# A change to a kernel

A Trainium2 kernel in raw Bass. Each change is traced through the code before it is run; then its result is given, and at the end why.

## The inputs

From the reference program:

~~~python
D_MODEL = 1024
BATCH = 1
SEQ = 512
DEPTH = 1
SSD_EXPAND = 2
D_SSD = SSD_EXPAND * D_MODEL
SSD_HEADDIM = 64
SSD_HEADS = D_SSD // SSD_HEADDIM
SSD_GROUPS = 8
SSD_STATE = 128
SSD_CONV = 4
SSD_CHUNK = 128
D_XBC = D_SSD + 2 * SSD_GROUPS * SSD_STATE
POOL_WINDOWS = (2, 4, 8, 16)
POOL_GROUPS = len(POOL_WINDOWS)
D_POOL = D_MODEL
POOL_GDIM = D_POOL // POOL_GROUPS
N_BRANCHES = 2
SPLIT_OFFSETS = (D_SSD, D_SSD + D_XBC, D_SSD + D_XBC + SSD_HEADS, D_SSD + D_XBC + SSD_HEADS + D_POOL)
D_IN_PROJ = D_SSD + D_XBC + SSD_HEADS + D_POOL + N_BRANCHES * D_MODEL
N_EXPERTS = 64
TOP_K = 8
N_EXPERT_GROUPS = 8
EXPERTS_PER_GROUP = N_EXPERTS // N_EXPERT_GROUPS
TOPK_GROUPS = 4
D_EXPERT = 256
D_SHARED = 256
ROUTED_SCALE = 2.5
MOE_BLOCK = 128
N_ADA = 6
EPS = 1e-6
DEPTH_2 = 2
N_A = DEPTH_2 // 2
N_B = DEPTH_2 - N_A
PLE_DIM = 256
RWKV_HEAD = 64
RWKV_HEADS = D_MODEL // RWKV_HEAD
DECAY_LORA = 64
ICLR_LORA = 64
GN_EPS = 64e-5
DIFF_HEAD = 64
ROPE_DIMS = DIFF_HEAD // 4
def setup_inputs(seed=0):
    out = dict(first_inputs(seed))
    for name, value in second_inputs(seed + 1).items():
        if name != "x":
            out[name + "_2"] = value
    return out
def setup_inputs(seed=0):
    import zlib
    import numpy as np
    out = dict(_drawn_inputs(seed))
    spreads = {}
    factors = {'D_skip': 3.647,
     'ssd_norm_g': 2.738,
     'pool_scale': 2.736,
     'norm_post_2': 3.162,
     'a_lnx_g_2': 3.975,
     'a_lnx_b_2': 2.958,
     'kv_norm_2': 3.965,
     'b_subln_2': 7.096,
     'ple_norm_2': 3.332}
    for name, (base, spread) in spreads.items():
        noise = np.random.default_rng([zlib.crc32(name.encode()), seed]).standard_normal(out[name].shape)
        drawn = base * np.exp(spread * noise) if base else spread * noise
        out[name] = jnp.asarray(drawn.astype(out[name].dtype))
    for name, factor in factors.items():
        out[name] = (out[name] * factor).astype(out[name].dtype)
    return out
~~~

## The kernel

This version passes the check below. Parts that the changes do not touch are left out, as marked.

~~~python
import numpy as np
import concourse.bass as bass
from concourse import mybir
F32 = mybir.dt.float32
I32 = mybir.dt.int32
ALU = mybir.AluOpType
ACT = mybir.ActivationFunctionType
AX = mybir.AxisListType
ds = bass.ds
P, T, D, KD, NT = 128, 512, 1024, 8, 4
HEAD = 64
E_ALL, F_E = 64, 256
# ... lines 13 to 22 left out
    def tick(self, *key):
        self.n += self.by
        if key:
            assert key not in self.named, (self.name, key)
            self.named[key] = self.n
        return self.sem, self.by
    def at(self, *key):
        if key not in self.named and key not in self.known:
            self.book.setdefault("unknown", set()).add((self.name, key))
        return self.sem, self.named.get(key, self.known.get(key, 1))
# ... lines 33 to 44 left out
FIRST = 4096
class Turns(Signal):
    first = FIRST
    def at(self, key, i):
        return self.sem, self.first + self.named.get((key,), self.known.get((key,), self.by)) + i * self.known.get("all", self.by)
# ... lines 50 to 55 left out
def const_table():
# ... lines 57 to 80 left out
    turn = np.zeros((P, P))
# ... lines 82 to 117 left out
class Weights:
    N = 6
    def __init__(self, K):
        self.K, self.next = K, 0
# ... lines 122 to 129 left out
    def tick(self, i):
        return self.arrived[i % self.N].tick(i)
# ... lines 132 to 145 left out
        self.psum = nc.alloc_psum_tensor("psum_all", [P, 8, 512], F32)
# ... lines 147 to 187 left out
    def c(self, name):
        a, n = CONST_COLS[name]
        return self.consts[:, a:a + n]
# ... lines 191 to 193 left out
    def bank(self, b, signal, *key):
        if self.held[b] is not None:
            s, k = self.held[b]
            self.nc.tensor.wait_ge(*s.at(*k))
        self.held[b] = signal, key
        return self.psum[:, b, :]
    def unit(self, n, signal, *key):
        before = dict.fromkeys(self.held[b] for b in (2 * n, 2 * n + 1))
        for earlier in before:
            if earlier is not None:
                s, k = earlier
                self.nc.tensor.wait_ge(*s.at(*k))
        self.held[2 * n] = self.held[2 * n + 1] = signal, key
# ... lines 207 to 216 left out
def column_terms(w, j, src, rows=KD):
# ... lines 218 to 220 left out
        last = K.nc.tensor.transpose(out, a, K.c("ident")[0:a.shape[0], 0:a.shape[0]])
# ... lines 222 to 231 left out
def pe_added_sum(K, q, name, last, added=None):
# ... lines 233 to 240 left out
def dve_add_square(K, q, name, k, added=None):
# ... lines 242 to 260 left out
    K.nc.scalar.add_instruction(mybir.InstLoadActFuncSet(act_func_set_id=LN_AND_EXP, name=K.nc.get_next_instruction_name(),
                                                         engine=mybir.EngineType.Activation))
def act_rstd(K, q, name, table=True):
# ... lines 264 to 288 left out
    K.eps_here = q.dve.at("eps")
    act_rstd(K, q, "mix")
def dve_ada(K, q, s, i, after=None):
# ... lines 292 to 311 left out
        at = 32 * (k % 4)
        ins = pe.matmul(K.psum[at:at + 32, b, 0:256], K.c_act[:, k:k + 1].to_broadcast([P, 32]), w[:, k, :],
                        start=k < 4, stop=k >= 4)
# ... lines 315 to 320 left out
    dve.tensor_scalar(K.ada[s % 2][:, :], K.psum[:, 4 + s % 2, 0:256], 1.0 / 32, None, ALU.mult).then_inc(*q.dve.tick("rows", s))
# ... lines 322 to 324 left out
    for half in range(2):
        ins = pe.matmul(K.psum[:, 6, 2 * s + half:2 * s + half + 1], acc[:, half * P:half * P + P], K.c("ones")[:, 0:1],
                        start=True, stop=True)
# ... lines 328 to 384 left out
        at = K.big_at
        self.W, self.cs_all = K.carve(4, NT, P), K.carve(4, T)
        self.ytok, self.t1 = K.carve(NT, 256), K.carve(NT, 256)
        self.rows = K.big[0:32, at:at + 12 * T].rearrange("p (a b) -> p a b", b=T)
# ... lines 389 to 398 left out
        ins = pe.matmul(K.psum[0:32, 4, :], wt[:, k, :], K.u[:, k, :], start=k == 0, stop=k == KD - 1)
# ... lines 400 to 475 left out
        dve.tensor_scalar(diag[:, c, :], K.c("ident")[0:32, 0:32], e1[:, (c + 1) * P - 1:(c + 1) * P], None, ALU.mult) \
# ... lines 477 to 621 left out
        act.activation(X.nss, X.ss, ACT.Ln, scale=1.0 / 256, bias=K.eps[:, 0:1]).then_inc(*q.act.tick())
        act.wait_ge(*q.act.now())
        act.activation(X.nss, X.nss, ACT.Exp, scale=-0.5).then_inc(*q.act.tick("rstd", b))
# ... lines 625 to 646 left out
def ssd_dve(K, X, q, it):
# ... lines 648 to 687 left out
    if b >= 0:
        merge = lambda a: a.rearrange("p a b -> p (a b)")
        for i in range(2):
            two = slice(2 * i, 2 * i + 2)
# ... lines 692 to 739 left out
def rows_dve(K, q, key, R, src_read=None):
# ... lines 741 to 760 left out
        ins = pe.matmul(out, w[:, k, :], x[:, k, :], start=first and k == 0, stop=k == n - 1, skip_group_check=not first)
# ... lines 762 to 780 left out
def seven_pe(K, q, n, R, key, B, Z, r1_read, between=None):
# ... lines 782 to 834 left out
        at = self.spare_at = K.big_at
# ... lines 836 to 839 left out
        K.big_at = at
# ... lines 841 to 871 left out
        at = CONST_COLS[f"inv{win}"][0]
# ... lines 873 to 917 left out
        self.K, self.w0 = K, w0
        K.big_at = X.spare_at
# ... lines 920 to 937 left out
    def unit(self, n):
        K, loads = self.K, self.loads_of(n)
        if n < self.OUTER:
            return Columns(K.W.tile(loads[0], 16, P), K.W.tile(loads[1], 16, P), self.wide[n % 2])
        if (n - self.OUTER) % 3 == 2:
            w = K.W.tile(loads[0], KD, 256)
            return Columns(w[:, :, 0:P], w[:, :, P:2 * P], self.narrow[n % 2])
        w = two_tiles(K, loads[0], KD, P)
        return Columns(w[:, 0], w[:, 1], self.narrow[n % 2])
# ... lines 947 to 970 left out
        rows, key, r1_read = C.mixed_rows, "mixed", (q.dve, "pool", n)
    else:
        rows, key, r1_read = C.u_rows, "u", (q.act, "c11", n)
# ... lines 974 to 1081 left out
class Embedding:
    FIRST = 3
    N = KD - FIRST
# ... lines 1085 to 1156 left out
def blocks():
    alone = lambda r: [(r, 0, 0, 128)]
    two = lambda r, s: [(r, 0, 0, 64), (s, 0, 64, 128)]
    most = lambda r, s: [(r, 0, 0, 96), (s, 0, 96, 128)]
    more = lambda r, s, t: [(r, 128, 0, 32), (s, 128, 32, 64), (t, 0, 64, 128)]
    for j in range(4):
        yield from (alone(8 + 4 * j), most(24 + 2 * j, 56 + 2 * j), two(36 + 5 * j, 37 + 5 * j), most(25 + 2 * j, 57 + 2 * j))
        yield from (alone(2 * j), alone(2 * j + 1), more(2 * j, 2 * j + 1, 32 + j))
        yield from (alone(9 + 4 * j), two(38 + 5 * j, 39 + 5 * j))
        if j % 2:
            yield two(35 + 5 * j, 40 + 5 * j)
        yield from (alone(10 + 4 * j), alone(11 + 4 * j))
# ... lines 1169 to 1239 left out
        for half in range(2):
# ... lines 1241 to 1250 left out
        ins = pe.matmul(K.psum[half(k % 2), 5, :], wt[:, k, :], K.u[:, k, :], start=k < 2, stop=k >= KD - 2)
# ... lines 1252 to 1255 left out
        ins = pe.matmul(K.psum[:, 4, t * E_ALL:(t + 1) * E_ALL], tile(K.sq[0], t), K.c("eye64"), start=True, stop=True)
# ... lines 1257 to 1268 left out
        for half in range(2):
# ... lines 1270 to 1272 left out
def router_dve(K, X, q, before):
    dve, G = K.nc.vector, 8
# ... lines 1275 to 1371 left out
        ins = pe.matmul(K.psum[:, 5, t * E_ALL:(t + 1) * E_ALL], tile(X.chosenT, t), X.swap[e], start=True, stop=True)
    ins.then_inc(*q.pe.tick("mine"))
    for t in range(NT):
        ins = pe.matmul(K.psum[:, 6, t * E_ALL:(t + 1) * E_ALL], tile(X.scoreT, t), X.swap[e], start=True, stop=True)
# ... lines 1376 to 1447 left out
    dve, info, rows, parts = K.nc.vector, X.info[b % X.TURN], K.rows[b % X.TURN], BLOCKS[b]
# ... lines 1449 to 1451 left out
    dve.tensor_copy(info[:, 0:2 + len(parts)], K.psum[:, 7, 0:2 + len(parts)]).then_inc(*q.dve.tick("rows", b))
# ... lines 1453 to 1476 left out
def turn_pe(K, X, q, e):
    pe, x = K.nc.tensor, X.x_rows[e % X.AHEAD]
    pe.wait_ge(*K.gathered[e % X.AHEAD].at(e))
    for half in range(2):
        K.bank(5 + half, q.act, "turn", e, half)
        transposes(K, [(tile(K.psum[:, 5 + half, :], j), x[:, (4 * half + j) * P:(4 * half + j + 1) * P]) for j in range(4)]) \
            .then_inc(*q.pe.tick("turn", e, half))
def turn_act(K, X, q, e):
# ... lines 1485 to 1487 left out
    for half in range(2):
        act.wait_ge(*q.pe.at("turn", e, half))
        act.activation(xT[:, 4 * half:4 * half + 4, :].rearrange("p a b -> p (a b)"), K.psum[:, 5 + half, :], ACT.Copy) \
            .then_inc(*q.act.tick("turn", e, half))
# ... lines 1492 to 1496 left out
def gate_up_pe(K, X, q, b):
    pe, xT, bank = K.nc.tensor, X.xT[b % 2], b % 2
    pe.wait_ge(*q.act.at("turn", b, 1))
# ... lines 1500 to 1538 left out
    for half in range(2):
# ... lines 1540 to 1545 left out
def y_act(K, X, q, e):
# ... lines 1547 to 1552 left out
    act.activation(X.y[e % len(X.y)][:, 0:512], K.psum[:, 2, :], ACT.Copy).then_inc(*q.act.tick("y", e))
# ... lines 1554 to 1566 left out
    pool, y, rows, parts = K.nc.gpsimd, X.y[e % len(X.y)], K.rows[e % X.TURN], BLOCKS[e]
# ... lines 1568 to 1577 left out
    pool.indirect_dma_start(K.total_rows, bass.IndirectOffsetOnAxis(ap=rows[:, n:n + 1], axis=0), y, None,
                            bounds_check=T - 1, oob_is_err=False, compute_op=ALU.add).then_inc(*K.added.tick(e))
    for i in range(1, len(parts)):
        pool.wait_ge(*(K.added_other.now() if K.added_other.n else K.cleared.at("all_in")))
        pool.indirect_dma_start(K.other_rows, bass.IndirectOffsetOnAxis(ap=rows[:, 2 + i:3 + i], axis=0), y, None,
                                bounds_check=T - 1, oob_is_err=False, compute_op=ALU.add) \
# ... lines 1584 to 1611 left out
        for half in range(2):
# ... lines 1613 to 1640 left out
        for half in range(2):
# ... lines 1642 to 1707 left out
def extra_dve_choose(K, X, q, i):
# ... lines 1709 to 1721 left out
    tt(X.tmp4, X.far, X.hot.unsqueeze(1).to_broadcast([P, NT, E_ALL]), ALU.mult).then_inc(*q.dve.tick())
# ... lines 1723 to 1725 left out
    tt(X.tmp4, X.weight, X.hot.unsqueeze(1).to_broadcast([P, NT, E_ALL]), ALU.mult).then_inc(*q.dve.tick())
# ... lines 1727 to 1732 left out
    dve.tensor_copy(X.rhs[0][:, :, 2:3], X.wx.unsqueeze(2)).then_inc(*q.dve.tick("select"))
def extra_dve(K, X, q, i):
    dve, info, rows = K.nc.vector, X.info[0], K.rows[0]
# ... lines 1736 to 1753 left out
def extra_pe(K, X, q, i):
# ... lines 1755 to 1759 left out
    for half in range(2):
        transposes(K, [(tile(K.psum[:, 5 + half, :], j), x[:, (4 * half + j) * P:(4 * half + j + 1) * P]) for j in range(4)]) \
            .then_inc(*q.pe.tick(f"turn{half}"))
    pe.wait_ge(*q.act.at("turn", i))
# ... lines 1764 to 1773 left out
    for half in range(2):
        ins = products(pe, K.psum[:, 2 + half, :],
                       [(X.hidT[0][:, j, :], tiles(2, 2, D)[:, j, half * 512:half * 512 + 512]) for j in range(2)])
    ins.then_inc(*q.pe.tick("down"))
def extra_act(K, X, q, i):
    act = K.nc.scalar
    for half in range(2):
        act.wait_ge(*q.pe.at(f"turn{half}", i))
        act.activation(X.xT[0][:, 4 * half:4 * half + 4, :].rearrange("p a b -> p (a b)"), K.psum[:, 5 + half, :], ACT.Copy) \
            .then_inc(*q.act.tick(*(("turn",) if half else ())))
# ... lines 1784 to 1786 left out
    act.activation(X.y[0][:, 0:512], K.psum[:, 2, :], ACT.Copy).then_inc(*q.act.tick("y"))
def extra_pool(K, X, q, i):
    pool, rows = K.nc.gpsimd, K.rows[0]
    pool.wait_ge(*q.dve.at("rows", i))
    pool.sem_inc(K.waits_alone, 1)
    pool.indirect_dma_start(X.x_rows[0], None, K.u_rows, bass.IndirectOffsetOnAxis(ap=rows[:, 0:1], axis=0)) \
# ... lines 1793 to 1797 left out
    pool.indirect_dma_start(K.total_rows, bass.IndirectOffsetOnAxis(ap=rows[:, 1:2], axis=0), X.y[0], None,
                            compute_op=ALU.add).then_inc(*K.turn_added.tick("added"))
# ... lines 1800 to 1860 left out
    pe, rows = K.nc.tensor, slice(32 * (k % 4), 32 * (k % 4) + 32)
# ... lines 1862 to 1945 left out
        self.rows = {c: Rows(self.mix[c], extras[n]) for c, n in ((R_, 0), (K_, 1), (V_, 0))}
        self.p1, self.p5 = K.sq_both[:, 0:HALF], K.sq_both[:, HALF:T]
        self.sets = [Seven(K, (0, 1, 2)), Seven(K, (3, 4, 5))]
def inputs_sp(K, A, w0):
# ... lines 1950 to 1955 left out
    K.nc.sync.dma_start(K.W.slots[i % K.W.N][0:HEAD, 0:D], A["a_w2_2"][0]).then_inc(*K.W.arrived[i % K.W.N].tick())
    K.nc.sync.dma_start(K.W.slots[i % K.W.N][HEAD:P, 0:D], A["a_a2_2"][0]).then_inc(*K.W.tick(i))
# ... lines 1958 to 1964 left out
        ins = pe.matmul(K.psum[:, j % 4, :], K.W.tile(w, KD, 256)[:, k, j % 2 * P:(j % 2 + 1) * P], X.mix[c][:, k, :],
                        start=k == 0, stop=k == KD - 1)
# ... lines 1967 to 2027 left out
def inputs_act(K, A, X, q, before, w0, scratch, XP, qp):
# ... lines 2029 to 2042 left out
    def seven(n):
# ... lines 2044 to 2051 left out
        act.activation(X.out[i % 4][:, 0:HALF], Z.r1, ACT.Copy).then_inc(*q.act.tick("c11", n))
# ... lines 2053 to 2071 left out
    at = CONST_COLS["scan64"][0]
    act.dma_start(XP.scan, A["shape_consts"][:, at:at + T]).then_inc(*K.scan_in.tick("scan64"))
    for j in range(2):
        evict(G_, j, j % 4, ACT.Silu)
    ln_and_exp(K)
    pair_act(K, XP, qp, 0)
    for j in range(2, 4):
        evict(G_, j, j % 4, ACT.Silu)
    ln_and_exp(K)
    ln_act(K, XP, qp, 0)
    length_act(K, XP, qp, 0)
    expm_act(K, XP, qp, 0)
# ... lines 2084 to 2156 left out
EARLY_LOADS = 3
class Pairs:
# ... lines 2159 to 2165 stand in the diff
        self.ins, self.gate = [K.carve(5, T) for _ in range(2)], [K.carve(T) for _ in range(2)]
        self.scan, self.one_minus = K.carve(T), K.carve(KD)
        self.L, self.Em, self.Ep, self.En, self.kk, self.kk2, self.rl, self.k2 = (K.carve(T) for _ in range(8))
        self.be, self.ka, self.TaT = K.carve(T), K.carve(T), K.carve(T)
        self.alrh = [K.carve(NT, 2, P) for _ in range(2)]
        self.rkr = [K.carve(T) for _ in range(3)]
        self.alt, self.Wv, self.WX = blocks(), blocks(), blocks()
        self.vt, self.kat, self.bet = two(), two(), two()
        self.St, self.SP = K.carve(HEAD), K.carve(HEAD)
        self.ends = [K.carve(T // HEAD) for _ in range(2)]
        slots = [K.W.slots[(K.W.next + EARLY_LOADS + n) % K.W.N] for n in range(3)]
# ... lines 2177 to 2184 stand in the diff
UNIT = {"y": 2, "T16": 0, "G16": 1, "A16": 1, "G32": 0, "T32": 1, "A32": 0, "TaT": 1, "Wv": 0, "C2": 1, "C1": 0, "MT": 1,
        "WX": 0, "NT": 1, "N": 0, "MT2": 1, "M2": 0, "P": 1, "NT3": 0, "Q": 1, "X": 0}
TOKENS_BANK = {"tv": 7, "tka": 7, "tal": 7, "tbe": 0}
def outside(p):
    return not 0 <= p < KD
def half(r):
    return slice(HEAD * r, HEAD * (r + 1))
def chunk(a, c):
    return a[:, HEAD * c:HEAD * (c + 1)]
def al_rh(X, p, c):
    half_of, slot, u = place(c, 0)
    return X.alrh[p % 2][:, 2 * u + slot, :, HEAD * half_of:HEAD * (half_of + 1)]
def place(c, layout):
    u, tile_bit, half_bit = c // 4, c // 2 % 2, c % 2
    return (tile_bit, half_bit, u) if layout == 0 else (half_bit, tile_bit, u)
def block(slot, u, h):
    return 4 * slot + 2 * u + h
def unit(K, name):
    return K.psum[:, 2 * UNIT[name]:2 * UNIT[name] + 2, 0:256]
def in_unit(K, name, rows, slot, u, h):
    return K.psum[rows, 2 * UNIT[name] + slot, P * u + HEAD * h:P * u + HEAD * h + HEAD]
def two_slots(a):
    return a.rearrange("p (s b) n -> p s (b n)", s=2)
def tokens_pe(K, q, p, name, srcs):
    b = TOKENS_BANK[name]
# ... lines 2210 to 2233 stand in the diff
        for slot in range(2):
            for r, h in ((0, 0), (1, 1), (0, 1), (1, 0)):
# ... lines 2236 to 2278 left out
        r, slot, u = place(c, 1)
        at = 256 * slot + P * u
        ins = pe.matmul(K.psum[half(r), b + h, at:at + P], chunk(X.ka, c)[half(h)], al_rh(X, p, c)[half(h)],
                        start=True, stop=True)
    ins.then_inc(*q.pe.tick("C2", p))
def MT_pe(K, X, q, p):
    if outside(p):
        return
    pe, b = K.nc.tensor, 2 * UNIT["MT"]
# ... lines 2288 to 2290 left out
    for c, h in quarters(0):
        r, slot, u = place(c, 0)
        at = P * slot + HEAD * u
        ins = pe.matmul(K.psum[half(r), b + h, at:at + HEAD], al_rh(X, p, c)[half(h), 0], chunk(X.be, c)[half(h)],
                        start=True, stop=True)
    ins.then_inc(*q.pe.tick("MT", p))
def N_pe(K, X, q, p):
    if outside(p):
# ... lines 2299 to 2398 stand in the diff
        r, slot, u = place(c, 0)
        at = P * u + HEAD * slot
# ... lines 2401 to 2422 stand in the diff
    r, slot, u = place(c, 1)
    pe, n, rows = K.nc.tensor, p % 2, half(r)
    if c == 0:
        for name in ("tv read", "tka read", "tbe read"):
            pe.wait_ge(*q.act.at(name, p))
    pe.wait_ge(*q.dve.at("nU", p, c))
    K.bank(6, q.dve, "S", p, c + 1)
# ... lines 2430 to 2434 left out
        ins = pe.matmul(K.psum[half(h), 6, 0:HEAD], X.kat[n][rows, i, :], X.vt[n][rows, i, :], start=False, stop=True)
    ins.then_inc(*q.pe.tick("to S", p, c))
def inside_pe(K, X, q, p):
    if outside(p):
        return
    pe, n = K.nc.tensor, p % 2
    pe.wait_ge(*q.act.at("tv read", p))
    for name in ("qb", "qk"):
        pe.wait_ge(*q.dve.at(name, p))
    pe.wait_ge(*q.dve.at("nU", p, 7))
    K.unit(UNIT["y"], q.dve, "y", p)
    for u in range(2):
        for h in range(2):
            for slot, r in ((0, 0), (1, 1), (1, 0), (0, 1)):
                i = block(slot, u, h)
                pe.matmul(in_unit(K, "y", half(slot), r, u, h), X.qb[n][half(r), i, :], X.nU[n][half(r), i, :],
                          start=True, stop=False)
            for slot, r in ((0, 0), (1, 1), (1, 0), (0, 1)):
                i = block(slot, u, h)
                ins = pe.matmul(in_unit(K, "y", half(slot), r, u, h), X.qk[n][half(r), i, :], X.vt[n][half(r), i, :],
                                start=False, stop=True)
    ins.then_inc(*q.pe.tick("y", p))
def turn_y_pe(K, X, q, p):
    if outside(p):
# ... lines 2459 to 2470 stand in the diff
        return
    K.nc.tensor.wait_ge(*q.act.at("yf", p))
# ... lines 2473 to 2486 left out
def bonus_pe(K, X, q, p):
    if outside(p):
        return
    K.nc.tensor.wait_ge(*q.dve.at("rk", p))
# ... lines 2491 to 2499 stand in the diff
    mean_pe(K, X, q, s - 2)
    early.pe(s == KD + 1, 2)
# ... lines 2502 to 2549 left out
def take_act(K, q, p, name, dst):
    act = K.nc.scalar
    act.wait_ge(*q.pe.at(name, p))
    act.activation(two_slots(dst), unit(K, name), ACT.Copy).then_inc(*q.act.tick(name + " read", p))
def take_tokens_act(K, q, p, name, dst):
    act = K.nc.scalar
    act.wait_ge(*q.pe.at(name, p))
    act.activation(dst, K.psum[:, TOKENS_BANK[name], :].rearrange("p (b n) -> p b n", n=HEAD), ACT.Copy) \
        .then_inc(*q.act.tick(name + " read", p))
# ... lines 2559 to 2564 left out
def tka_act(K, X, q, p):
    if outside(p):
        return
    if p >= 2:
        K.nc.scalar.wait_ge(*q.pe.at("to S", p - 2, 6))
    take_tokens_act(K, q, p, "tka", X.kat[p % 2])
def tbe_act(K, X, q, p):
    if outside(p):
        return
    if p >= 2:
        K.nc.scalar.wait_ge(*q.pe.at("to S", p - 2, 6))
    take_tokens_act(K, q, p, "tbe", X.bet[p % 2])
def tal_act(K, X, q, p):
    if outside(p):
        return
    if p >= 1:
        K.nc.scalar.wait_ge(*q.pe.at("TaT", p - 1))
    take_tokens_act(K, q, p, "tal", X.alt)
def N_act(K, X, q, p):
    if outside(p):
        return
    if p >= 1:
        K.nc.scalar.wait_ge(*q.pe.at("Q", p - 1))
# ... lines 2588 to 2594 left out
def M2_act(K, X, q, p):
# ... lines 2596 to 2599 left out
    K.nc.scalar.wait_ge(*q.dve.at("A1", p))
# ... lines 2601 to 2607 left out
def P_act(K, X, q, p):
    if outside(p):
        return
    for name in ("MT2", "M2"):
        K.nc.scalar.wait_ge(*q.pe.at(name, p))
    take_act(K, q, p, "P", X.N)
def Q_act(K, X, q, p):
    if outside(p):
# ... lines 2616 to 2623 stand in the diff
    if p >= 1:
        for name in ("Wv", "TaT"):
            K.nc.scalar.wait_ge(*q.pe.at(name, p - 1))
    take_act(K, q, p, "X", X.X)
# ... lines 2628 to 2651 stand in the diff
    if p >= 1:
        K.nc.scalar.wait_ge(*q.pe.at("Wv", p - 1))
    take_act(K, q, p, "WX", X.WX)
def Wv_act(K, X, q, p):
    if outside(p):
        return
    if p >= 1:
        K.nc.scalar.wait_ge(*q.dve.at("nU", p - 1, 7))
    take_act(K, q, p, "Wv", X.Wv)
def TaT_act(K, X, q, p):
# ... lines 2662 to 2664 left out
    if p >= 1:
        act.wait_ge(*q.pe.at("from S", p - 1, 7))
    act.wait_ge(*q.pe.at("TaT", p))
    act.activation(X.TaT.rearrange("p (u t n) -> p t u n", t=2, n=P),
                   unit(K, "TaT").rearrange("p t (u n) -> p t u n", n=P), ACT.Copy) \
        .then_inc(*q.act.tick("TaT read", p))
def kk_act(K, X, q, p):
# ... lines 2672 to 2678 left out
    act.activation(X.kk, X.ins[p % 2][:, K_IN, :], ACT.Copy, scale=K.col("a_k_k_2", p)).then_inc(*q.act.tick("kk", p))
def kk2_act(K, X, q, p):
# ... lines 2681 to 2687 left out
def rate_act(K, X, q, p):
# ... lines 2689 to 2698 left out
def expp_act(K, X, q, p):
# ... lines 2700 to 2707 left out
def expn_act(K, X, q, p):
# ... lines 2709 to 2730 left out
def length_act(K, X, q, p):
    if outside(p):
        return
# ... lines 2734 to 2739 stand in the diff
    act = K.nc.scalar
    act.wait_ge(*q.pe.at("turn y", p))
    if p >= 1:
        act.wait_ge(*q.pe.at("var", p - 1))
    act.activation(X.yf, K.psum[:, 7, :], ACT.Copy).then_inc(*q.act.tick("yf", p))
# ... lines 2745 to 2770 left out
def pair_act(K, X, q, s):
    T32_act(K, X, q, s - 2)
    if s != 1:
# ... lines 2774 to 2779 stand in the diff
    tv_act(K, X, q, s - 1)
    kk2_act(K, X, q, s)
    WX_act(K, X, q, s - 1)
    kk_act(K, X, q, s)
    NT_act(K, X, q, s - 1)
    N_act(K, X, q, s - 1)
    MT2_act(K, X, q, s - 1)
    M2_act(K, X, q, s - 1)
    tal_act(K, X, q, s - 1)
    expn_act(K, X, q, s)
    rate_act(K, X, q, s)
    P_act(K, X, q, s - 1)
# ... lines 2792 to 2803 stand in the diff
def mask_dve(K, X, q, p, key, dst, mask, src):
    dve = K.nc.vector
    dve.tensor_tensor(heads_first(dst), src, K.c(mask).unsqueeze(1).unsqueeze(1).to_broadcast([P, 2, NT, HEAD]), ALU.mult) \
# ... lines 2807 to 2815 left out
def of_MT(K, q, p):
    K.nc.vector.wait_ge(*q.pe.at("MT", p))
    return unit(K, "MT").rearrange("p h (t n) -> p h t n", n=HEAD)
def M_dve(K, X, q, p):
# ... lines 2820 to 2826 stand in the diff
        return
    if p >= 2:
        K.nc.vector.wait_ge(*q.pe.at("y", p - 2))
    mask_dve(K, X, q, p, "qb", X.qb[p % 2], "upeq64", of_C1(K, q, p, 1))
def ak_dve(K, X, q, p):
    if outside(p):
        return
    if p >= 1:
        K.nc.vector.wait_ge(*q.pe.at("WX", p - 1))
# ... lines 2836 to 2841 left out
    mask_dve(K, X, q, p, "qk", X.qk[p % 2], "upeq64", of_C2(K, q, p, 1))
def MT_dve(K, X, q, p):
# ... lines 2844 to 2850 stand in the diff
        return
    if p >= 1:
        K.nc.vector.wait_ge(*q.pe.at("G16", p - 1))
    mask_dve(K, X, q, p, "O16", X.O16, "neg_off16", of_MT(K, q, p))
def O32_dve(K, X, q, p):
    if outside(p):
        return
    if p >= 1:
        K.nc.vector.wait_ge(*q.pe.at("G32", p - 1))
    mask_dve(K, X, q, p, "O32", X.O32, "neg_off32", of_MT(K, q, p))
def with_eye_dve(K, X, q, p, name, dst, src):
    K.nc.vector.tensor_tensor(dst, src, K.c("eye64").unsqueeze(1).to_broadcast([P, 8, HEAD]), ALU.add).then_inc(*q.dve.tick(name, p))
def A1_dve(K, X, q, p):
    if outside(p):
        return
    K.nc.vector.wait_ge(*q.dve.at("M", p))
# ... lines 2867 to 2905 stand in the diff
    dve = K.nc.vector
    if p >= 1:
        dve.wait_ge(*q.pe.at("from S", p - 1, 7))
        dve.wait_ge(*q.dve.at("SP", p - 1, 6))
    dve.memset(X.St, 0.0).then_inc(*q.dve.tick("S", p, 0))
def nU_dve(K, X, q, p, c):
    if outside(p):
        return
    r, slot, u = place(c, 1)
    dve, rows, i, at = K.nc.vector, half(r), block(slot, u, 0), P * (c % 2)
    if c == 0:
        dve.wait_ge(*q.act.at("Wv read", p))
        if p >= 2:
            dve.wait_ge(*q.pe.at("y", p - 2))
# ... lines 2920 to 2934 stand in the diff
    dve = K.nc.vector
    dve.wait_ge(*q.dve.at("S", p, c))
    if c == 0:
        dve.wait_ge(*q.dve.at("ends", p))
    dve.tensor_scalar(X.SP, X.St, X.ends[p % 2][:, c:c + 1], None, ALU.mult).then_inc(*q.dve.tick("SP", p, c))
def S_dve(K, X, q, p, c):
# ... lines 2941 to 2943 left out
    dve.wait_ge(*q.pe.at("to S", p, c - 1))
    dve.wait_ge(*q.dve.at("SP", p, c - 1))
    dve.scalar_tensor_tensor(X.St, K.psum[:, 6, 0:HEAD], X.ends[p % 2][:, c - 1:c], X.SP, ALU.mult, ALU.add) \
        .then_inc(*q.dve.tick("S", p, c))
# ... lines 2948 to 2980 left out
def ends_dve(K, X, q, p):
# ... lines 2982 to 2985 left out
    if p >= 2:
        dve.wait_ge(*q.dve.at("S", p - 2, 7))
# ... lines 2988 to 3057 left out
    dve.tensor_tensor(X.rkr[p % 3], K.psum[:, 7, :], X.ins[p % 2][:, V_IN, :], ALU.mult).then_inc(*q.dve.tick("rkv", p))
# ... lines 3059 to 3067 stand in the diff
        return
# ... lines 3069 to 3087 left out
def out_dve(K, X, q, p):
    if outside(p):
        return
    dve = K.nc.vector
    dve.wait_ge(*K.gate_in[p % 2].at(p))
# ... lines 3093 to 3153 stand in the diff
    start_be_dve(K, X, q, s)
    be_dve(K, X, q, s)
# ... lines 3156 to 3189 left out
    def unit(self, w0, n):
        w = self.K.W.tile(w0 + 6 + n, KD, 256)
        return Columns(w[:, :, 0:P], w[:, :, P:2 * P], self.T[n])
# ... lines 3193 to 3212 left out
    def bank(self, j):
        return self.banks[j] if j < len(self.banks) else j % min(len(self.banks), 4)
# ... lines 3215 to 3268 left out
def after_act(K, A, X, n, q, early, before, w0, more):
# ... lines 3270 to 3277 left out
    for j in range(KD):
        act.wait_ge(*(q.pe.at("out", j) if j % 2 == 0 else q.pe.at("w", w0 + j // 2)))
        act.activation(X.out[:, j, :], K.psum[:, early.bank(j), :], ACT.Copy).then_inc(*q.act.tick("out", j))
# ... lines 3281 to 3381 left out
    def unit(self, K, f, w0):
        w = two_tiles(K, w0 + 2 * f, KD, P)
        return Columns(w[:, 0], w[:, 1], self.T)
# ... lines 3385 to 3425 left out
def rope_pe(K, X, q, h, name, src):
    K.nc.tensor.wait_ge(*q.act.at(name, h))
    K.bank(6, q.dve, "turned " + name, h)
    K.nc.tensor.matmul(K.psum[:, 6, :], K.c("turn"), src, start=True, stop=True).then_inc(*q.pe.tick("turned " + name, h))
# ... lines 3430 to 3433 left out
def first_head_pe(K, X, q, w0, before, added):
# ... lines 3435 to 3455 left out
    pe.matmul(K.psum[:, 6, :], K.c("turn"), X.q[0], start=True, stop=True).then_inc(*q.pe.tick("turned q", 0))
# ... lines 3457 to 3466 left out
def first_head_act(K, X, q, w0):
# ... lines 3468 to 3472 left out
    act.activation(X.k[0], K.psum[:, 4, :], ACT.Copy).then_inc(*q.act.tick("k", 0))
    act.wait_ge(*q.pe.at("w", w0 + 1))
    act.activation(X.v[0], K.psum[:, 7, :], ACT.Copy).then_inc(*q.act.tick("v", 0))
# ... lines 3476 to 3578 left out
def turn_probs_act(K, X, q, h, qb):
    act, n = K.nc.scalar, (qb + 1) * P
    act.wait_ge(*q.pe.at("pT", h, qb))
    act.activation(X.pT[qb % 2][:, 0:n], K.psum[:, 5, 0:n], ACT.Copy).then_inc(*q.act.tick("pT", h, qb))
# ... lines 3583 to 3592 left out
def attention_act(K, A, X, q, s, w0):
# ... lines 3594 to 3599 left out
    if front:
        act.wait_ge(*q.pe.at("q", f))
        act.activation(X.q[f % 2], K.psum[:, 6, :], ACT.Copy, scale=HEAD ** -0.5).then_inc(*q.act.tick("q", f))
# ... lines 3603 to 3607 left out
    if front:
        act.wait_ge(*q.pe.at("k", f))
        act.activation(X.k[f % 2], K.psum[:, 7, :], ACT.Copy).then_inc(*q.act.tick("k", f))
# ... lines 3611 to 3622 left out
    if front:
        act.wait_ge(*q.pe.at("w", w0 + 2 * f + 1))
        act.activation(X.v[f % 2], K.psum[:, 7, :], ACT.Copy).then_inc(*q.act.tick("v", f))
    if back:
        turn_probs_act(K, X, q, h, 3)
def seven_head_act(K, X, q, s, w0):
# ... lines 3629 to 3634 left out
    act.activation(to_q[:, 0:HALF], Z.r1, ACT.Copy, scale=HEAD ** -0.5).then_inc(*q.act.tick("c11", n))
# ... lines 3636 to 3639 left out
    act.activation(to_q[:, HALF:T], to_q[:, HALF:T], ACT.Copy, scale=HEAD ** -0.5).then_inc(*q.act.tick("q", f))
# ... lines 3641 to 3646 left out
    act.activation(X.k[f % 2], K.psum[:, 7, :], ACT.Copy).then_inc(*q.act.tick("k", f))
# ... lines 3648 to 3650 left out
    act.activation(X.v[f % 2], K.psum[:, 7, :], ACT.Copy).then_inc(*q.act.tick("v", f))
# ... lines 3652 to 3853 left out
def recurrence(K, A, before, w):
    q, qp = Steps(K, "rin"), Steps(K, "pair")
# ... lines 3856 to 3858 left out
    XP = Pairs(K)
# ... lines 3860 to 4001 left out
~~~

## The check

Each version is built for the chip and then run in the instruction-level simulator with its race detector on. The run must end, and the outputs must be finite and agree with the reference within bounds. A version can fail by a data race, a semaphore race, a deadlock, NaN or inf, wrong values, a read of memory that it has not written, or a refusal by the build. The simulator fills memory that was never written with NaN and refuses most reads of bytes that still belong to an earlier tile.

## Change 1, to the kernel above

~~~diff
--- before.py
+++ after.py
@@ -2159,7 +2159,7 @@
     def __init__(self, K):
         blocks = lambda: K.carve(8, HEAD)
         two = lambda: [blocks() for _ in range(2)]
-        self.nU, self.yt = two(), two()
+        self.nU, self.yt, self.XT, self.G = two(), blocks(), blocks(), blocks()
         self.yf, self.dv, self.gs = K.carve(T), K.carve(T), K.carve(T)
         assert K.big_at <= GATE_COLS
         K.big_at = GATE_COLS + STORE_COLS
@@ -2177,8 +2177,7 @@
         spare = [s[:, T * i:T * (i + 1)].rearrange("p (b n) -> p b n", n=HEAD) for s in slots for i in range(4)]
         self.M, self.MT, self.N, self.NT, self.X, self.O16, self.O32, self.ak = spare[0:8]
         self.qb, self.qk = spare[8:10], spare[10:12]
-        self.A2, self.A4 = blocks(), blocks()
-        self.A1 = self.A8 = self.X
+        self.A1, self.M8T = blocks(), blocks()
 R_IN, K_IN, V_IN, W_IN, A_IN, G_IN = range(6)
 STORED = {R_: R_IN, K_: K_IN, V_: V_IN, W_: W_IN, A_: A_IN, G_: G_IN}
 SLOW = float(np.exp(-0.5))
@@ -2210,24 +2209,30 @@
     K.bank(b, q.act, name + " read", p)
     transposes(K, [(tile(K.psum[:, b, :], 2 * slot + u), srcs(2 * u + slot)) for slot in range(2) for u in range(2)]) \
         .then_inc(*q.pe.tick(name, p))
-def turned_pe(K, q, p, name, lhsT, rhs, reader):
+def eye(K):
+    return K.c("eye64").unsqueeze(1).to_broadcast([P, 8, HEAD])
+def turned_pe(K, q, p, name, terms, reader):
     pe = K.nc.tensor
     K.unit(UNIT[name], reader, name + " read", p)
     for u in range(2):
         for h in range(2):
-            for slot, r in ((0, 0), (1, 1), (1, 0), (0, 1)):
-                i = block(slot, u, h)
-                ins = pe.matmul(in_unit(K, name, half(slot), r, u, h), lhsT[half(r), i, :], rhs[half(r), i, :], start=True, stop=True)
+            for n, (lhsT, rhs) in enumerate(terms):
+                for slot, r in ((0, 0), (1, 1), (1, 0), (0, 1)):
+                    i = block(slot, u, h)
+                    ins = pe.matmul(in_unit(K, name, half(slot), r, u, h), lhsT[half(r), i, :], rhs[half(r), i, :],
+                                    start=n == 0, stop=n == len(terms) - 1)
     ins.then_inc(*q.pe.tick(name, p))
-def straight_pe(K, q, p, name, lhsT, rhs, reader):
+def straight_pe(K, q, p, name, terms, reader):
     pe = K.nc.tensor
     K.unit(UNIT[name], reader, name + " read", p)
     for slot in range(2):
         for u in range(2):
             for h in range(2):
                 i = block(slot, u, h)
-                for r in range(2):
-                    ins = pe.matmul(in_unit(K, name, half(r), slot, u, h), lhsT[half(r), i, :], rhs[half(r), i, :], start=True, stop=True)
+                for n, (lhsT, rhs) in enumerate(terms):
+                    for r in range(2):
+                        ins = pe.matmul(in_unit(K, name, half(r), slot, u, h), lhsT[half(r), i, :], rhs[half(r), i, :],
+                                        start=n == 0, stop=n == len(terms) - 1)
     ins.then_inc(*q.pe.tick(name, p))
 def quarters(layout):
     for u in range(2):
@@ -2299,100 +2304,100 @@
         return
     for name in ("M", "MT"):
         K.nc.tensor.wait_ge(*q.dve.at(name, p))
-    turned_pe(K, q, p, "N", X.MT, X.M, q.act)
+    turned_pe(K, q, p, "N", ((X.MT, X.M),), q.act)
 def NT_pe(K, X, q, p):
     if outside(p):
         return
     for name in ("M", "MT"):
         K.nc.tensor.wait_ge(*q.dve.at(name, p))
-    turned_pe(K, q, p, "NT", X.M, X.MT, q.act)
+    turned_pe(K, q, p, "NT", ((X.M, X.MT),), q.act)
 def P_pe(K, X, q, p):
     if outside(p):
         return
-    for name in ("A1", "A4"):
-        K.nc.tensor.wait_ge(*q.dve.at(name, p))
-    turned_pe(K, q, p, "P", X.A4, X.A1, q.act)
+    K.nc.tensor.wait_ge(*q.dve.at("A1", p))
+    K.nc.tensor.wait_ge(*q.act.at("MT2 read", p))
+    turned_pe(K, q, p, "P", ((X.MT, X.A1), (eye(K), X.A1)), q.act)
 def M2_pe(K, X, q, p):
     if outside(p):
         return
     for name in ("N read", "NT read"):
         K.nc.tensor.wait_ge(*q.act.at(name, p))
-    turned_pe(K, q, p, "M2", X.NT, X.N, q.act)
+    turned_pe(K, q, p, "M2", ((X.NT, X.N),), q.act)
 def MT2_pe(K, X, q, p):
     if outside(p):
         return
     for name in ("N read", "NT read"):
         K.nc.tensor.wait_ge(*q.act.at(name, p))
-    turned_pe(K, q, p, "MT2", X.N, X.NT, q.act)
+    turned_pe(K, q, p, "MT2", ((X.N, X.NT),), q.act)
 def Q_pe(K, X, q, p):
     if outside(p):
         return
-    K.nc.tensor.wait_ge(*q.dve.at("A2", p))
-    K.nc.tensor.wait_ge(*q.act.at("P read", p))
-    straight_pe(K, q, p, "Q", X.A2, X.N, q.act)
+    for name in ("NT read", "P read"):
+        K.nc.tensor.wait_ge(*q.act.at(name, p))
+    straight_pe(K, q, p, "Q", ((X.NT, X.N), (eye(K), X.N)), q.act)
 def NT3_pe(K, X, q, p):
     if outside(p):
         return
     for name in ("M2 read", "MT2 read"):
         K.nc.tensor.wait_ge(*q.act.at(name, p))
-    turned_pe(K, q, p, "NT3", X.M, X.MT, q.dve)
+    turned_pe(K, q, p, "NT3", ((X.M, X.MT),), q.act)
 def X_pe(K, X, q, p):
     if outside(p):
         return
-    K.nc.tensor.wait_ge(*q.dve.at("NT3 read", p))
-    K.nc.tensor.wait_ge(*q.act.at("Q read", p))
-    turned_pe(K, q, p, "X", X.A8, X.NT, q.act)
+    for name in ("NT3 read", "Q read"):
+        K.nc.tensor.wait_ge(*q.act.at(name, p))
+    turned_pe(K, q, p, "X", ((X.M8T, X.NT), (eye(K), X.NT)), q.act)
 def T16_pe(K, X, q, p):
     if outside(p):
         return
     K.nc.tensor.wait_ge(*q.act.at("X read", p))
-    turned_pe(K, q, p, "T16", X.X, K.c("eye64").unsqueeze(1).to_broadcast([P, 8, HEAD]), q.act)
+    turned_pe(K, q, p, "T16", ((X.X, eye(K)),), q.act)
 def G16_pe(K, X, q, p):
     if outside(p):
         return
     K.nc.tensor.wait_ge(*q.dve.at("O16", p))
     K.nc.tensor.wait_ge(*q.act.at("X read", p))
-    turned_pe(K, q, p, "G16", X.O16, X.X, q.act)
+    turned_pe(K, q, p, "G16", ((X.O16, X.X),), q.act)
 def A16_pe(K, X, q, p):
     if outside(p):
         return
     for name in ("T16 read", "G16 read"):
         K.nc.tensor.wait_ge(*q.act.at(name, p))
-    turned_pe(K, q, p, "A16", X.MT, X.M, q.dve)
+    turned_pe(K, q, p, "A16", ((X.XT, X.G), (X.XT, eye(K))), q.act)
 def T32_pe(K, X, q, p):
     if outside(p):
         return
-    K.nc.tensor.wait_ge(*q.dve.at("A16 read", p))
-    turned_pe(K, q, p, "T32", X.X, K.c("eye64").unsqueeze(1).to_broadcast([P, 8, HEAD]), q.act)
+    K.nc.tensor.wait_ge(*q.act.at("A16 read", p))
+    turned_pe(K, q, p, "T32", ((X.X, eye(K)),), q.act)
 def G32_pe(K, X, q, p):
     if outside(p):
         return
-    for name in ("O32", "A16 read"):
-        K.nc.tensor.wait_ge(*q.dve.at(name, p))
-    turned_pe(K, q, p, "G32", X.O32, X.X, q.act)
+    K.nc.tensor.wait_ge(*q.dve.at("O32", p))
+    K.nc.tensor.wait_ge(*q.act.at("A16 read", p))
+    turned_pe(K, q, p, "G32", ((X.O32, X.X),), q.act)
 def A32_pe(K, X, q, p):
     if outside(p):
         return
     for name in ("T32 read", "G32 read"):
         K.nc.tensor.wait_ge(*q.act.at(name, p))
-    turned_pe(K, q, p, "A32", X.MT, X.M, q.dve)
+    turned_pe(K, q, p, "A32", ((X.XT, X.G), (X.XT, eye(K))), q.act)
 def WX_pe(K, X, q, p):
     if outside(p):
         return
     K.nc.tensor.wait_ge(*q.dve.at("ak", p))
     K.nc.tensor.wait_ge(*q.act.at("tv read", p))
-    turned_pe(K, q, p, "WX", X.ak, X.vt[p % 2], q.act)
+    turned_pe(K, q, p, "WX", ((X.ak, X.vt[p % 2]),), q.act)
 def Wv_pe(K, X, q, p):
     if outside(p):
         return
-    K.nc.tensor.wait_ge(*q.dve.at("A32 read", p))
+    K.nc.tensor.wait_ge(*q.act.at("A32 read", p))
     K.nc.tensor.wait_ge(*q.act.at("WX read", p))
-    turned_pe(K, q, p, "Wv", X.X, X.WX, q.act)
+    turned_pe(K, q, p, "Wv", ((X.X, X.WX),), q.act)
 def TaT_pe(K, X, q, p):
     if outside(p):
         return
     pe, b = K.nc.tensor, 2 * UNIT["TaT"]
-    pe.wait_ge(*q.dve.at("A32 read", p))
+    pe.wait_ge(*q.act.at("A32 read", p))
     pe.wait_ge(*q.act.at("tal read", p))
     K.unit(UNIT["TaT"], q.act, "TaT read", p)
     for c, h in quarters(0):
@@ -2401,22 +2406,25 @@
         ins = pe.matmul(K.psum[half(h), b + r, at:at + HEAD], X.alt[half(r), block(slot, u, h), :],
                         X.X[half(r), block(slot, u, h), :], start=True, stop=True)
     ins.then_inc(*q.pe.tick("TaT", p))
+Y_BANK, NEW_AT = 4, 256
 def from_state_pe(K, X, q, p, c):
     if outside(p):
         return
-    pe, at = K.nc.tensor, P * (c % 2)
+    pe = K.nc.tensor
     if c == 0:
         pe.wait_ge(*q.act.at("TaT read", p))
+        K.unit(2, q.act, "y from S", p)
     pe.wait_ge(*q.dve.at("S", p, c))
-    for h in range(2):
-        K.bank(4 + h, q.dve, "from S read", p, c)
     rows = half(place(c, 1)[0])
     for h in range(2):
-        pe.matmul(K.psum[rows, 4 + h, at:at + HEAD], chunk(X.TaT, c)[half(h), :], X.St[half(h), :], start=True, stop=True)
-    rows = half(place(c, 0)[0])
+        pe.matmul(K.psum[rows, Y_BANK + h, NEW_AT:NEW_AT + HEAD], chunk(X.TaT, c)[half(h), :], X.St[half(h), :], start=True, stop=True)
     for h in range(2):
-        ins = pe.matmul(K.psum[rows, 4 + h, at + HEAD:at + P], al_rh(X, p, c)[half(h), 1, :], X.St[half(h), :], start=True, stop=True)
+        ins = pe.matmul(y_of(K, c, h), al_rh(X, p, c)[half(h), 1, :], X.St[half(h), :], start=True, stop=True)
     ins.then_inc(*q.pe.tick("from S", p, c))
+def y_of(K, c, h):
+    r, slot, u = place(c, 0)
+    at = P * slot + HEAD * u
+    return K.psum[half(r), Y_BANK + h, at:at + HEAD]
 def to_state_pe(K, X, q, p, c):
     if outside(p):
         return
@@ -2459,12 +2467,11 @@
         return
     K.nc.tensor.wait_ge(*q.dve.at("y", p))
     K.bank(7, q.act, "yf", p)
-    rows = two_slots(X.yt[p % 2])
+    rows = two_slots(X.yt)
     out = K.psum[:, 7, :].rearrange("p (u t r n) -> p u r t n", t=2, r=2, n=HEAD)
-    ident = K.c("ident").rearrange("p (t n) -> p t n", n=HEAD)
     for u in range(2):
         for slot in range(2):
-            ins = K.nc.tensor.matmul(out[:, u, slot], rows[:, slot, P * u:P * u + P], ident, start=True, stop=True)
+            ins = K.nc.tensor.transpose(out[:, u, slot], rows[:, slot, P * u:P * u + P], K.c("ident"))
     ins.then_inc(*q.pe.tick("turn y", p))
 def mean_pe(K, X, q, p):
     if outside(p):
@@ -2491,9 +2498,9 @@
     K.bank(7, q.dve, "rkv", p)
     K.nc.tensor.matmul(K.psum[:, 7, :], K.c("same_head"), X.rkr[p % 3], start=True, stop=True).then_inc(*q.pe.tick("rkr", p))
 def pair_pe(K, X, q, s, early):
-    inside_pe(K, X, q, s - 2)
     early.pe(s == KD + 1, 1)
     T16_pe(K, X, q, s - 1)
+    inside_pe(K, X, q, s - 2)
     turn_y_pe(K, X, q, s - 2)
     early.pe(s == KD + 1, 1)
     G16_pe(K, X, q, s - 1)
@@ -2616,8 +2623,19 @@
         return
     for name in ("MT2", "M2"):
         K.nc.scalar.wait_ge(*q.pe.at(name, p))
-    K.nc.scalar.wait_ge(*q.dve.at("A2", p))
     take_act(K, q, p, "Q", X.NT)
+def NT3_act(K, X, q, p):
+    if outside(p):
+        return
+    if p >= 1:
+        K.nc.scalar.wait_ge(*q.pe.at("X", p - 1))
+    take_act(K, q, p, "NT3", X.M8T)
+def add_X_act(K, X, q, p, name):
+    if outside(p):
+        return
+    for reader in (("T16", "G16") if name == "A16" else ("T32", "G32")):
+        K.nc.scalar.wait_ge(*q.pe.at(reader, p))
+    take_act(K, q, p, name, X.X)
 def X_act(K, X, q, p):
     if outside(p):
         return
@@ -2628,24 +2646,25 @@
 def T16_act(K, X, q, p):
     if outside(p):
         return
-    K.nc.scalar.wait_ge(*q.pe.at("NT3", p))
-    K.nc.scalar.wait_ge(*q.dve.at("A4", p))
-    take_act(K, q, p, "T16", X.MT)
+    if p >= 1:
+        K.nc.scalar.wait_ge(*q.pe.at("A32", p - 1))
+    take_act(K, q, p, "T16", X.XT)
 def G16_act(K, X, q, p):
     if outside(p):
         return
-    K.nc.scalar.wait_ge(*q.pe.at("NT3", p))
-    take_act(K, q, p, "G16", X.M)
+    if p >= 1:
+        K.nc.scalar.wait_ge(*q.pe.at("A32", p - 1))
+    take_act(K, q, p, "G16", X.G)
 def T32_act(K, X, q, p):
     if outside(p):
         return
     K.nc.scalar.wait_ge(*q.pe.at("A16", p))
-    take_act(K, q, p, "T32", X.MT)
+    take_act(K, q, p, "T32", X.XT)
 def G32_act(K, X, q, p):
     if outside(p):
         return
     K.nc.scalar.wait_ge(*q.pe.at("A16", p))
-    take_act(K, q, p, "G32", X.M)
+    take_act(K, q, p, "G32", X.G)
 def WX_act(K, X, q, p):
     if outside(p):
         return
@@ -2734,6 +2753,15 @@
     act = K.nc.scalar
     act.wait_ge(*q.act.at("ln", p))
     act.activation(X.rl, X.rl, ACT.Exp, scale=-0.5).then_inc(*q.act.tick("length", p))
+def take_y_act(K, X, q, p):
+    if outside(p):
+        return
+    act = K.nc.scalar
+    act.wait_ge(*q.pe.at("from S", p, 7))
+    if p >= 1:
+        act.wait_ge(*q.pe.at("turn y", p - 1))
+    act.activation(X.yt.rearrange("p (t h) n -> p h t n", h=2),
+                   K.psum[:, Y_BANK:Y_BANK + 2, 0:256].rearrange("p h (t n) -> p h t n", n=HEAD), ACT.Copy).then_inc(*q.act.tick("y from S", p))
 def yf_act(K, X, q, p):
     if outside(p):
         return
@@ -2774,6 +2802,7 @@
         ln_act(K, X, q, s - 1)
         length_act(K, X, q, s - 1)
         expm_act(K, X, q, s - 1)
+    add_X_act(K, X, q, s - 2, "A32")
     TaT_act(K, X, q, s - 2)
     Wv_act(K, X, q, s - 2)
     sd_act(K, X, q, s - 3)
@@ -2792,12 +2821,15 @@
     gain_act(K, X, q, s - 3)
     tka_act(K, X, q, s - 1)
     expp_act(K, X, q, s)
+    NT3_act(K, X, q, s - 1)
     Q_act(K, X, q, s - 1)
     X_act(K, X, q, s - 1)
+    take_y_act(K, X, q, s - 2)
     T16_act(K, X, q, s - 1)
     yf_act(K, X, q, s - 2)
     G16_act(K, X, q, s - 1)
     y2_act(K, X, q, s - 2)
+    add_X_act(K, X, q, s - 1, "A16")
     tbe_act(K, X, q, s - 1)
     var_act(K, X, q, s - 2)
     G32_act(K, X, q, s - 1)
@@ -2820,7 +2852,7 @@
     if outside(p):
         return
     if p >= 1:
-        K.nc.vector.wait_ge(*q.pe.at("A32", p - 1))
+        K.nc.vector.wait_ge(*q.pe.at("NT3", p - 1))
     mask_dve(K, X, q, p, "M", X.M, "neg_up16", of_C1(K, q, p, 0))
 def qb_dve(K, X, q, p):
     if outside(p):
@@ -2844,7 +2876,8 @@
     if outside(p):
         return
     if p >= 1:
-        K.nc.vector.wait_ge(*q.pe.at("A32", p - 1))
+        for name in ("NT3", "P"):
+            K.nc.vector.wait_ge(*q.pe.at(name, p - 1))
     mask_dve(K, X, q, p, "MT", X.MT, "neg_low16", of_MT(K, q, p))
 def O16_dve(K, X, q, p):
     if outside(p):
@@ -2867,39 +2900,6 @@
     if p >= 1:
         K.nc.vector.wait_ge(*q.pe.at("P", p - 1))
     with_eye_dve(K, X, q, p, "A1", X.A1, X.M)
-def A2_dve(K, X, q, p):
-    if outside(p):
-        return
-    K.nc.vector.wait_ge(*q.act.at("NT read", p))
-    if p >= 1:
-        K.nc.vector.wait_ge(*q.pe.at("Q", p - 1))
-    with_eye_dve(K, X, q, p, "A2", X.A2, X.NT)
-def A4_dve(K, X, q, p):
-    if outside(p):
-        return
-    K.nc.vector.wait_ge(*q.act.at("MT2 read", p))
-    if p >= 1:
-        K.nc.vector.wait_ge(*q.pe.at("P", p - 1))
-    with_eye_dve(K, X, q, p, "A4", X.A4, X.MT)
-def A8_dve(K, X, q, p):
-    if outside(p):
-        return
-    dve = K.nc.vector
-    dve.wait_ge(*q.pe.at("NT3", p))
-    if p >= 1:
-        dve.wait_ge(*q.pe.at("X", p - 1))
-    eye = K.c("eye64").unsqueeze(1).to_broadcast([P, 4, HEAD])
-    for slot in range(2):
-        ins = dve.tensor_tensor(X.A8[:, 4 * slot:4 * slot + 4, :], unit(K, "NT3")[:, slot].rearrange("p (b n) -> p b n", n=HEAD),
-                                eye, ALU.add)
-        ins.then_inc(*(q.dve.tick() if slot == 0 else q.dve.tick("NT3 read", p)))
-def add_X_dve(K, X, q, p, name):
-    if outside(p):
-        return
-    dve = K.nc.vector
-    dve.wait_ge(*q.pe.at(name, p))
-    dve.wait_ge(*(q.act.at("X read", p) if name == "A16" else q.dve.at("A16 read", p)))
-    dve.tensor_tensor(two_slots(X.X), two_slots(X.X), unit(K, name), ALU.add).then_inc(*q.dve.tick(name + " read", p))
 def start_S_dve(K, X, q, p):
     if outside(p):
         return
@@ -2920,15 +2920,6 @@
     dve.wait_ge(*q.pe.at("from S", p, c))
     dve.scalar_tensor_tensor(X.nU[p % 2][rows, i:i + 2, :], K.psum[rows, 4:6, at:at + HEAD], -1.0,
                              X.Wv[rows, i:i + 2, :], ALU.mult, ALU.subtract).then_inc(*q.dve.tick("nU", p, c))
-def yt_dve(K, X, q, p, c):
-    if outside(p):
-        return
-    r, slot, u = place(c, 0)
-    dve, rows, i, at = K.nc.vector, half(r), block(slot, u, 0), P * (c % 2)
-    if c == 0 and p >= 2:
-        dve.wait_ge(*q.pe.at("turn y", p - 2))
-    dve.wait_ge(*q.pe.at("from S", p, c))
-    dve.tensor_copy(X.yt[p % 2][rows, i:i + 2, :], K.psum[rows, 4:6, at + HEAD:at + P]).then_inc(*q.dve.tick("from S read", p, c))
 def SP_dve(K, X, q, p, c):
     if outside(p):
         return
@@ -3059,9 +3050,9 @@
 def inside_dve(K, X, q, p):
     if outside(p):
         return
-    dve, yt = K.nc.vector, X.yt[p % 2]
+    dve, yt = K.nc.vector, X.yt
     dve.wait_ge(*q.pe.at("y", p))
-    dve.wait_ge(*q.dve.at("from S read", p, 7))
+    dve.wait_ge(*q.act.at("y from S", p))
     dve.tensor_tensor(two_slots(yt), two_slots(yt), unit(K, "y"), ALU.add).then_inc(*q.dve.tick("y", p))
 def dv_dve(K, X, q, p):
     if outside(p):
@@ -3093,61 +3084,48 @@
     dve.wait_ge(*q.dve.at("with bonus", p))
     dve.tensor_tensor(K.u[:, p, :], X.dv, X.gate[p % 2], ALU.mult).then_inc(*q.dve.tick("out", p))
 def pair_dve(K, X, q, s):
-    yt_dve(K, X, q, s - 2, 0)
     qk_dve(K, X, q, s - 1)
     ak_dve(K, X, q, s - 1)
     S_dve(K, X, q, s - 2, 1)
     SP_dve(K, X, q, s - 2, 1)
     M_dve(K, X, q, s - 1)
     nU_dve(K, X, q, s - 2, 1)
-    yt_dve(K, X, q, s - 2, 1)
     qb_dve(K, X, q, s - 1)
     S_dve(K, X, q, s - 2, 2)
     MT_dve(K, X, q, s - 1)
     SP_dve(K, X, q, s - 2, 2)
     nU_dve(K, X, q, s - 2, 2)
-    yt_dve(K, X, q, s - 2, 2)
     O16_dve(K, X, q, s - 1)
     S_dve(K, X, q, s - 2, 3)
     O32_dve(K, X, q, s - 1)
     nU_dve(K, X, q, s - 2, 3)
     A1_dve(K, X, q, s - 1)
     SP_dve(K, X, q, s - 2, 3)
-    yt_dve(K, X, q, s - 2, 3)
     S_dve(K, X, q, s - 2, 4)
     rkv_dve(K, X, q, s - 1)
     nU_dve(K, X, q, s - 2, 4)
     SP_dve(K, X, q, s - 2, 4)
-    yt_dve(K, X, q, s - 2, 4)
-    A2_dve(K, X, q, s - 1)
     S_dve(K, X, q, s - 2, 5)
     scan_dve(K, X, q, s)
     nU_dve(K, X, q, s - 2, 5)
     SP_dve(K, X, q, s - 2, 5)
-    yt_dve(K, X, q, s - 2, 5)
     ends_dve(K, X, q, s - 1)
-    A4_dve(K, X, q, s - 1)
     S_dve(K, X, q, s - 2, 6)
     SP_dve(K, X, q, s - 2, 6)
     nU_dve(K, X, q, s - 2, 6)
-    yt_dve(K, X, q, s - 2, 6)
     S_dve(K, X, q, s - 2, 7)
     nU_dve(K, X, q, s - 2, 7)
-    yt_dve(K, X, q, s - 2, 7)
     normed_dve(K, X, q, s - 3)
-    A8_dve(K, X, q, s - 1)
     start_S_dve(K, X, q, s - 1)
     inside_dve(K, X, q, s - 2)
     add_bonus_dve(K, X, q, s - 3)
     out_dve(K, X, q, s - 3)
     k2_dve(K, X, q, s)
     dv_dve(K, X, q, s - 2)
-    add_X_dve(K, X, q, s - 1, "A16")
     rk_dve(K, X, q, s)
     SP_dve(K, X, q, s - 1, 0)
     rh_dve(K, X, q, s)
     before_dve(K, X, q, s)
-    add_X_dve(K, X, q, s - 1, "A32")
     ka_dve(K, X, q, s)
     unit_dve(K, X, q, s)
     al_dve(K, X, q, s)
~~~

### Trace

1. The hunks in order.
 - `Pairs`: `yt` goes from two buffers to one. `XT` and `G` are new. `A1` gets its own block and `M8T` is new. `A2`, `A4` and `A8` go.
 - `turned_pe` and `straight_pe` take lists of terms and accumulate them in PSUM; `eye(K)` is new.
 - P, Q, X, A16 and A32 add the identity as a second matmul term; the waits of P, Q and X move from DVE to ACT.
 - `from_state_pe`: new values go to column 256 of banks 4 and 5, and y goes through `y_of` to columns 0 to 255. The per-chunk bank wait becomes one `K.unit(2, q.act, "y from S", p)`.
 - `turn_y_pe` uses a transpose. `pair_pe` moves `inside_pe` behind `T16_pe`.
 - ACT gains `NT3_act`, `add_X_act` and `take_y_act`; T16/G16/T32/G32 write `XT` and `G`.
 - DVE loses A2, A4, A8, add_X and `yt_dve`; `M_dve` and `MT_dve` wait on other readers; `inside_dve` waits on ACT.

2. Space. One block is 8 * 64 fp32, 2 KiB. The first region goes from 4 to 5 blocks beside three `T`-wide tiles: 7 * 512 = 3584 columns before, 4096 after, counted from its start. `assert K.big_at <= GATE_COLS` decides, and `GATE_COLS` and the start are left out. The second region swaps two blocks for two.

3. Accumulation in `turned_pe`: does the second term's partner lose its bits? For one (u, h) the four outputs are (half 0, bank 0), (half 1, bank 1), (half 1, bank 0), (half 0, bank 1). Each start lands in its own bank × quadrants, and the closing term of each follows before the next (u, h) starts. The Trainium skill's PSUM page says a first matmul clears bits over the bank × quadrants it writes, so no open group is cleared. In `straight_pe` the two r go to different halves of one bank, and both terms finish before the next h. Row tiles: in `turned_pe` operand half r always writes bank r, so different row tiles write different banks. Closed.

4. Algebra of the terms. X: `M8T` holds NT3, and `(X.M8T, X.NT)` plus `(eye, X.NT)` equals the old `A8` product. P: `MT` plus eye equals the old `A4`. Q: `NT` plus eye equals `A2`. A16: `XT.T @ G` plus `XT.T @ eye`; `XT` is the block transpose of X, so the second term restores X. This matches the old addition.

5. Buffer reuse. `MT`: P now reads it, and `MT_dve` waits `"NT3", "P"` of p-1. `M`: `M_dve` waits NT3. `M8T`: `NT3_act` waits `X` of p-1. `XT`, `G`: T16 and G16 wait `A32` of p-1; T32 and G32 wait `A16`. `X.X`: `add_X_act` waits its two PE readers. `NT`: Q_act waits `Q` through `take_act`, after which X reads it. Every rewrite is behind its last printed reader.

6. Order on ACT and PE: is there a cycle around `inside_pe`? It waits through `K.unit` on `"y from S"`. ACT issues `X_act(s-1)`, then `take_y_act(s-2)`, then `T16_act`. `T16_pe` needs only the X read, already earlier on ACT. `take_y_act` needs `"from S"` 7, which depends on DVE's `S` 7 chain. `inside_dve` follows `nU` 7. No cycle in the printed lines; part of the PE list is left out.

7. `turn_y_pe`: `out[:, u, slot]` is [128, 2, 64], the source [128, 128]. 128 elements per partition on both sides, fp32 into PSUM. Whether the builder accepts the 3-D output for a transpose is not printed.

8. `from_state_pe`, chunk by chunk. c = 0: `place(0, 1)` is (0, 0, 0), so the new values land at rows 0:64, banks 4 and 5, columns 256:320. `y_of` puts y at rows 0:64, columns 0:64. c = 1: `place(1, 1)` is (1, 0, 0), so new values land at rows 64:128, columns 256:320; `place(1, 0)` is (0, 1, 0), so y lands at rows 0:64, columns 128:192. c = 7: `place(7, 1)` is (1, 1, 1), new values at rows 64:128, columns 256:320; y at rows 64:128, columns 192:256.

9. Who reads columns 256:320? The consumer is `nU_dve`. Its header, printed in the kernel and in no hunk, is `dve, rows, i, at = K.nc.vector, half(r), block(slot, u, 0), P * (c % 2)`. The context line of the hunk at 2920 still reads `K.psum[rows, 4:6, at:at + HEAD]`. So c = 0 reads rows 0:64, columns 0:64, which is the y of chunk 0 instead of the state product. c = 1 reads rows 64:128, columns 128:192, while chunk 1 wrote y to rows 0:64: at p = 0 this is what an earlier phase left in banks 4 and 5. c = 7 reads rows 64:128, columns 128:192, where chunk 3 or 6 may have put y, never chunk 7's product. `NEW_AT` appears only in `from_state_pe`. No printed line reads columns 256:320.

10. The consequence. `nU` is formed as minus the PSUM value minus `Wv`; it feeds `to_state_pe`, so `S` is wrong from chunk 1, and `inside_pe`, so `y` is wrong. For c = 0 with `St` zero, both products are zero and the mistake is hidden; from c = 1 it shows. Is the data NaN? Banks 4 and 5 were filled over all 128 partitions earlier: `K.psum[:, 4 + s % 2, 0:256]` is read whole in `dve_ada_rows`, so columns 0:256 hold finite leftovers.

11. Is the read also a race? Chunk c+1's write waits `S` c+1, which waits `to S` c, which waits `nU` c; `inside_pe` waits `nU` 7. No PE write meets the read. At the end `take_y_act` and `nU_dve` 7 both wait on `"from S"` 7 and read banks 4 and 5 on two engines. The PSUM page counts reads against reads as a collision on the chip; two reads change no bytes, and whether the detector flags them is not printed.

12. Weighing. Certain on every schedule: `nU_dve` reads the old columns while the product sits at 256, giving finite wrong state and output. Possible: the read-read bank collision of step 11, the unseen `GATE_COLS`, and the transpose's output shape. The forecast is finite values that differ from the reference.

Verdict before the run: it gives wrong values (chance of passing: 4 in 100).

### Result

The version failed with a data race.

~~~text
PsumBankConflict: PSUM bank conflict (core 0): Activation READ(psum_all) and the earlier DVE READ(psum_all) both use PSUM bank 4, partitions 64-95, and nothing orders them: the earlier instruction is DVE instruction #1697 and engine Activation is only synchronized with DVE instructions through #1696.
Prior Instruction I-18128 : DVE TensorScalarPtr wait:S[pair_products]>=57 out=[dt.float32@big_set+1802624:[[28160, 64], [1, 128]]] in=[dt.float32@psum_all_set+264320:[[4096, 64], [512, 2], [1, 64]], -1, dt.float32@big_set+1825160:[[28160, 64], [1, 128]]] op0=AluOpType.mult reverse0=False op1=AluOpType.subtract reverse1=False apply_transpose=False is_tensor_scalar_addr=False is_scalar_tensor_tensor=True is_tensor_tensor_scan=False negate_second_output=False  update:S[pair_vectors]++1
Current Instruction I-18028 : ACT Activation wait:S[pair_products]>=57 out=[dt.float32@big_set+1024:[[28160, 128], [64, 2], [128, 4], [1, 64]]] in=[dt.float32@psum_all_set+2048:[[4096, 128], [512, 2], [1, 256]], 0, 1, 0] func=ActivationFunctionType.Copy  update:S[pair_activations]++1
~~~

## Trying a fix

Step 11 named this pair: DVE #1697 is `nU_dve` 7 of pair 0, at bank 4 column 128; Activation's `take_y_act`, ordered only through #1696, needs that tick. Step 9's fault stands beside it: `nU_dve` must read `NEW_AT`. Both need mending.

~~~diff
--- before.py
+++ after.py
@@ -2759,4 +2759,5 @@
     act = K.nc.scalar
     act.wait_ge(*q.pe.at("from S", p, 7))
+    act.wait_ge(*q.dve.at("nU", p, 7))
     if p >= 1:
         act.wait_ge(*q.pe.at("turn y", p - 1))
@@ -2913,5 +2914,5 @@
         return
     r, slot, u = place(c, 1)
-    dve, rows, i, at = K.nc.vector, half(r), block(slot, u, 0), P * (c % 2)
+    dve, rows, i, at = K.nc.vector, half(r), block(slot, u, 0), NEW_AT
     if c == 0:
         dve.wait_ge(*q.act.at("Wv read", p))
~~~

Activation then reads banks 4 and 5 only after the last `nU` read, and every `nU` takes the columns where its product lies. The new wait adds no cycle: `nU` 7 follows `S` 7 on DVE and needs only `"from S"` 7, already awaited. Space and tile sizes stay. The build reached the simulator, so the column assertion held. What remains is a later fault hidden so far, chiefly the moved `inside_pe` against left-out `early.pe` banks. Chance of passing: 80 in 100.

The patched version passed the check.

The run confirms that the patched version is free of the reported conflict and meets the value bounds; it was not run on a chip. The new wait cures the unordered reads. The `NEW_AT` hunk was not tested alone, so its separate effect is unproven. What is given up is the freedom of `take_y_act` to overlap the last `nU_dve` read. Making `nU_dve` 7 wait for `"y from S"` would order the same pair from the DVE side, untried. Whether it would close a cycle is not settled by the printed lines: `gain_act` of pair s-3 stands ahead of `take_y_act` on Activation with its waits left out, and `normed_dve` of that pair stands behind `nU_dve` 7 on DVE.

## Why change 1 failed

The deciding rule, from the message and the Trainium skill's PSUM page, is that two engines must not access one bank × quadrant unordered, reads included. The page measures overlapping ScalarE and VectorE reads raising `PSUM_COLLISION` with wrong data, so a chip can be harmed too; not run here.

Before the change both readers, `nU_dve` and `yt_dve`, sat on DVE, whose queue kept them in order.

The trace in hindsight. Step 11 found the exact pair, then dropped it with "two reads change no bytes, and whether the detector flags them is not printed". The reads change no byte of PSUM, but that does not make them safe: the PSUM page says colliding readers mostly get wrong data. The check's text names data races without naming bank conflicts, but that was no ground for dropping an unordered pair on one bank.

Step 12 then ranked it as merely possible. The missing order is in the code on every schedule, and the detector reports it during the run, before outputs are compared.

The column fault of step 9 is real in the printed code, and the patched version mends it by setting `at` to `NEW_AT`. What it would have given by itself is not run.

Step 9 also says that chunk 3 or 6 may have put y at rows 64:128, columns 128:192. `y_of` puts only chunk 3 there; chunk 6 goes to columns 64:128. Step 1 says that the waits of P move from DVE to ACT; `P_pe` still waits on DVE for `"A1"`.

To carry over. When a change moves one of two PSUM readers to another engine, check by bank × quadrant, whatever the columns, that waits order the two reads, directly or through another engine. Two reads by different engines that nothing orders are a conflict here.
